# A change to a kernel

A Trainium2 kernel in Tile. Each change is traced through the code before it is run; then its result is given, and at the end why.

## The inputs

From the reference program:

~~~python
D_MODEL = 2048
BATCH = 1
SEQ = 256
DEPTH = 1
A_HEADS = 8
A_EXPAND = 128
A_HEAD_V = 128
A_WIDTH = A_HEADS * A_EXPAND
A_CHUNK = 16
B_GROUPS = ((128, 1), (512, 4), (2048, 16))
B_HEADS_PER_GROUP = 4
B_HEADS = B_HEADS_PER_GROUP * len(B_GROUPS)
B_HEAD_DIM = 64
B_WIDTH = B_HEADS * B_HEAD_DIM
B_OUT = B_HEADS_PER_GROUP * B_HEAD_DIM
C_WIDTH = 768
C_KERNEL = 31
REL_BUCKETS = 32
REL_MAX_DIST = 2048
D_FF = 4 * D_MODEL
N_BRANCH = 3
IN_SPLITS = (A_WIDTH, A_WIDTH, A_HEADS * A_HEAD_V, A_HEADS * A_HEAD_V,
             B_WIDTH, B_WIDTH, B_WIDTH, C_WIDTH, C_WIDTH)
IN_WIDTH = sum(IN_SPLITS)
EPS = 1e-6
MASK_VALUE = -1e30
TINY = 1e-30
CTX_LEN = 256
GRID_W = 64
MIX_WIDTH = D_MODEL
MLSTM_HEAD_DIM = 128
MLSTM_HEADS = (MIX_WIDTH // 2) // MLSTM_HEAD_DIM
MLSTM_WIDTH = MLSTM_HEADS * MLSTM_HEAD_DIM
MLSTM_CHUNK = 128
DIFF_V_DIM = 128
DIFF_QK_DIM = DIFF_V_DIM // 2
DIFF_HEADS = (MIX_WIDTH - MLSTM_WIDTH) // DIFF_V_DIM
DIFF_WIDTH = DIFF_HEADS * DIFF_V_DIM
def setup_inputs(seed=0):
    out = dict(first_inputs(seed))
    for name, value in second_inputs(seed + 1).items():
        if name != "x":
            out[name + "_2"] = value
    return out
def setup_inputs(seed=0):
    import zlib
    import numpy as np
    out = dict(_drawn_inputs(seed))
    spreads = {}
    factors = {'rel_bias': 3.021,
     'mix_norm_pre': 4.448,
     'mix_norm_post': 5.625,
     'b_gate': 8.0,
     'hgrn_norm_w': 7.965,
     'conv_b': 8.0,
     'conv_ln_g': 7.338,
     'conv_ln_b': 43.084,
     'mlp_norm_pre': 5.333,
     'mlp_norm_post': 5.621,
     'g_pre_mix_2': 4.424,
     'g_post_mix_2': 4.104,
     'conv_qk_b_2': 64.0,
     'g_mlstm_2': 6.732,
     'lambda_q1_2': 64.0,
     'lambda_k1_2': 64.0,
     'lambda_q2_2': 8.0,
     'lambda_k2_2': 8.0,
     'g_diff_2': 12.138,
     'g_pre_ffn_2': 3.035,
     'g_post_ffn_2': 4.204,
     'conv_ffn_b_2': 8.0}
    for name, (base, spread) in spreads.items():
        noise = np.random.default_rng([zlib.crc32(name.encode()), seed]).standard_normal(out[name].shape)
        drawn = base * np.exp(spread * noise) if base else spread * noise
        out[name] = __import__('jax').numpy.asarray(drawn.astype(out[name].dtype))
    for name, factor in factors.items():
        out[name] = (out[name] * factor).astype(out[name].dtype)
    return out
~~~

## The kernel

This version passes the check below. Parts that the changes do not touch are left out, as marked.

~~~python
import math
from collections import deque
from contextlib import ExitStack
import numpy as np
import concourse.bacc as _bacc
import concourse.bass as bass
import concourse.tile as tile
from concourse import mybir
from concourse.bass_utils import run_bass_kernel_spmd as _run
from concourse._compat import with_exitstack
F32 = mybir.dt.float32
F32R = mybir.dt.float32r
I32 = mybir.dt.int32
AF = mybir.ActivationFunctionType
ALU = mybir.AluOpType
AX = mybir.AxisListType
PSUM = bass.MemoryType.PSUM
DRAM = bass.MemoryType.DRAM
P = 128
D = 2048
KD = D // P
T = 256
EPS = 1e-6
TINY = 1e-30
NEG = -1e30
FIRST = 10_000_000
N_S, N_X = 57, 12
RATES = (0.4, 0.4, 0.7, 0.2)
A_HEADS, A_W = 8, 1024
B_GROUPS = ((128, 1), (512, 4), (2048, 16))
B_SLOTS, B_HD, B_W = 4, 64, 768
C_W, C_K = 768, 31
REL_BUCKETS, REL_MAX_DIST = 32, 2048
OFF_AQ, OFF_AF, OFF_AI, OFF_AG = 0, 1024, 2048, 3072
OFF_BQ, OFF_BV, OFF_CA, OFF_CG = 4096, 5632, 6400, 7168
D_FF = 8192
M_HEADS, M_HD, M_W = 8, 128, 1024
OFF_MQ, OFF_MK, OFF_MV, OFF_MO, OFF_MG = 0, 1024, 2048, 3072, 4096
OFF_DQ, OFF_DK, OFF_DV = 4128, 5152, 6176
D_HEADS, D_QK, D_V = 8, 64, 128
GRID_W, ROPE_BASE = 64, 10000.0
D_FF_2 = 5632
LAM_INIT = 0.8 - 0.6 * math.exp(0.0)
HG_LEVELS = (1, 2, 4, 8, 16, 32)
def _constants():
    i = np.arange(P)
    ident = np.eye(P, dtype=np.float32)
    anti = np.ascontiguousarray(ident[::-1])
    upper = (i[:, None] <= i[None, :]).astype(np.float32)
    rot = np.zeros((P, P), np.float32)
    for p in range(P):
        if (p % 32) < 16:
            rot[p + 16, p] = -1.0
        else:
            rot[p - 16, p] = 1.0
    cst = np.concatenate([ident, anti, upper, rot], axis=1)
    parts = []
    for m in HG_LEVELS:
        tq = np.array([b * 2 * m + m + e for b in range(64 // m) for e in range(m)])
        same = (i[:, None] // (2 * m)) == (tq[None, :] // (2 * m))
        parts.append((same & ((i[:, None] % (2 * m)) < m)).astype(np.float32))
    hmask = np.concatenate(parts, axis=1)
    row = np.repeat(np.arange(T // GRID_W, dtype=np.float32), GRID_W)
    col = np.tile(np.arange(GRID_W, dtype=np.float32), T // GRID_W)
    nf = D_QK // 4
    inv = (np.float32(ROPE_BASE) ** (-np.arange(nf, dtype=np.float32) / np.float32(nf))).astype(np.float32)
    ang = np.stack([row[:, None] * inv, col[:, None] * inv], axis=1)
    ang = np.stack([ang, ang], axis=2).reshape(T, D_QK).astype(np.float32)
    trig = np.concatenate([np.tile(np.cos(ang).T, (2, 1)), np.tile(np.sin(ang).T, (2, 1))], axis=1)
    d = np.arange(512) - 256
    dist = np.maximum(d, 0)
    exact = REL_BUCKETS // 2
    with np.errstate(divide="ignore"):
        lg = np.log(np.maximum(dist, 1).astype(np.float32) / np.float32(exact)) / np.float32(
            math.log(REL_MAX_DIST / exact)) * np.float32(REL_BUCKETS - exact)
    large = exact + lg.astype(np.int32)
    bucket = np.where(dist < exact, dist, np.clip(large, exact, REL_BUCKETS - 1))
    onehot = np.zeros((REL_BUCKETS + 1, 3, 512), np.float32)
    for g, (window, dil) in enumerate(B_GROUPS):
        ok = (d >= 0) & (d % dil == 0) & (d // dil <= window // dil)
        for e in range(512):
            onehot[bucket[e] if ok[e] else REL_BUCKETS, g, 511 - e] = 1.0
    i, j = i[:, None], i[None, :]
    tri = np.concatenate([i >= j, i > j, i < j], axis=1).astype(np.float32)
    return {"k_cst": cst, "k_trig": trig.astype(np.float32), "k_tri": tri, "k_hmask": hmask,
            "k_onehot": onehot.reshape(REL_BUCKETS + 1, 3 * 512)}
class _Net:
    def __init__(self, ctx, tc, I):
        self.tc, self.nc, self.I = tc, tc.nc, I
        pool = lambda name, **kw: ctx.enter_context(tc.tile_pool(name=name, bufs=1, **kw))
        self.const = pool("const")
        self.wp = pool("wp")
        self.dp = pool("dp")
        self.ps = pool("ps", space=PSUM)
        self.dr = pool("dr", space=DRAM)
        self.n = 0
        self.marks = []
        self.bg = deque()
        self.rate, self.count = 0.0, 0.0
    def nm(self, s):
        self.n += 1
        return f"{s}{self.n}"
    def mark(self, label):
        self.marks.append((self.n, label))
    def load(self, dst, src):
        self.tc.keep_in_program_order(self.nc.sync.dma_start(dst, src))
    def keep(self, shape, name, dt=F32):
        return self.const.tile(shape, dt, tag=name, name=name)
    def S(self, name, shape=(P, 2, T), dt=F32):
        return self.dp.tile(list(shape), dt, tag="S", bufs=N_S, name=self.nm(name))
    def S_list(self, name, n, shape=(P, 2, T), dt=F32):
        return [self.S(name, shape, dt) for _ in range(n)]
    def X(self, name, shape=(P, 2, T), dt=F32):
        return self.dp.tile(list(shape), dt, tag="X", bufs=N_X, name=self.nm(name))
    def small(self, name, shape, bufs=12):
        return self.dp.tile(list(shape), F32, tag="sm", bufs=bufs, name=self.nm(name))
    def mp(self, name, shape=(P, 512), dt=F32):
        return self.ps.tile(list(shape), dt, tag="mp", bufs=4, name=self.nm(name))
    def acc(self, name, shape=(P, 2, T)):
        return self.ps.tile(list(shape), F32, tag="acc", bufs=4, name=self.nm(name))
    def split(self, hi, lo, x):
        self.nc.scalar.activation(hi, x, AF.Copy)
        self.nc.vector.tensor_tensor(lo, x, hi, op=ALU.subtract)
    def tick(self):
        self.count += self.rate
        while self.bg and self.count >= 1.0:
            self.count -= 1.0
            self.bg.popleft()[1]()
        if not self.bg:
            self.count = 0.0
    def need(self, label):
        while any(l == label for l, _ in self.bg):
            self.bg.popleft()[1]()
    def weights(self, w, r0, c0, ncol, nk=2):
        tc, nc = self.tc, self.nc
        with tc.high_priority(offset=FIRST):
            raw = self.wp.tile([P, nk, ncol], F32, tag="raw", bufs=5, name=self.nm("raw"))
            wh = self.wp.tile([P, nk, ncol], F32R, tag="wh", bufs=3, name=self.nm("wh"))
            wl = self.wp.tile([P, nk, ncol], F32R, tag="wl", bufs=3, name=self.nm("wl"))
            nc.sync.dma_start(raw, w[r0:r0 + nk * P, c0:c0 + ncol].rearrange("(k p) n -> p k n", p=P))
            self.split(wh, wl, raw)
        self.tick()
        return wh, wl
    @staticmethod
    def at(x, k):
        return x[k // 2][:, k % 2, :] if isinstance(x, (list, tuple)) else x[:, k, :]
    def col_product(self, w, r0, c0, ncol, acts, evac, nk=KD):
        self.col_products([(w, r0, c0, ncol, evac)], acts, range(nk // 2))
    def col_products(self, jobs, acts, order=range(KD // 2)):
        nc = self.nc
        banks = {}
        order = list(order)
        for u in order:
            for j, (w, r0, c0, ncol, evac) in enumerate(jobs):
                nm = ncol // P
                wh, wl = self.weights(w, r0 + u * 2 * P, c0, ncol)
                for a, (xh, xl) in enumerate(acts):
                    for b in range((nm + 1) // 2):
                        if u == order[0]:
                            banks[j, a, b] = self.acc("ca")
                        ms = range(2 * b, min(2 * b + 2, nm))
                        for kk in range(2):
                            k = 2 * u + kk
                            for m in ms:
                                po = banks[j, a, b][:, m % 2, :]
                                cs = slice(m * P, m * P + P)
                                first = u == order[0] and kk == 0 and m == ms[0]
                                last = u == order[-1] and kk == 1 and m == ms[-1]
                                nc.tensor.matmul(po, wh[:, kk, cs], self.at(xh, k), start=first, stop=False)
                                nc.tensor.matmul(po, wh[:, kk, cs], self.at(xl, k), start=False, stop=False)
                                nc.tensor.matmul(po, wl[:, kk, cs], self.at(xh, k), start=False, stop=last)
        for (j, a, b), ps in banks.items():
            with self.tc.high_priority(offset=FIRST // 2):
                jobs[j][4](a, b, ps)
    def row_product(self, w, r0, c0, ncol, acts, evac, order=range(KD // 2)):
        nc = self.nc
        order = list(order)
        banks = [[self.acc("ra", (P, ncol)) for _ in range(2)] for _ in acts]
        for u in order:
            wh, wl = self.weights(w, r0 + u * 2 * P, c0, ncol)
            for a, (xh, xl) in enumerate(acts):
                for t in range(2):
                    ts = slice(t * P, t * P + P)
                    for kk in range(2):
                        k = 2 * u + kk
                        po = banks[a][t]
                        first, last = u == order[0] and kk == 0, u == order[-1] and kk == 1
                        h, l = self.at(xh, k)[:, ts], self.at(xl, k)[:, ts]
                        nc.tensor.matmul(po, h, wh[:, kk, :], start=first, stop=False)
                        nc.tensor.matmul(po, h, wl[:, kk, :], start=False, stop=False)
                        nc.tensor.matmul(po, l, wh[:, kk, :], start=False, stop=last)
        for a in range(len(acts)):
            for t in range(2):
                with self.tc.high_priority(offset=FIRST // 2):
                    evac(a, t, banks[a][t])
    def setup(self):
        nc, I = self.nc, self.I
        cst = self.keep([P, 4 * P], "cst")
        nc.sync.dma_start(cst, I["k_cst"])
        self.ident, self.anti, self.upper, self.rot = (cst[:, i * P:(i + 1) * P] for i in range(4))
        self.ones = self.keep([P, P], "ones")
        nc.vector.memset(self.ones, 1.0)
        self.eps = self.keep([P, 1], "eps")
        nc.vector.memset(self.eps, EPS)
    def pack(self, name, rows):
        nc = self.nc
        n = sum(r.shape[0] for r in rows)
        st = self.X("pk", (P, P))
        out = self.keep([P, n], name)
        o = 0
        for r in rows:
            self.load(st[o:o + r.shape[0], :], r)
            o += r.shape[0]
        ps = self.mp("pk", (P, P))
        nc.tensor.transpose(ps[:, :n], st[:n, :], self.ident[:n, :n])
        nc.vector.tensor_copy(out, ps[:, :n])
        res, o = [], 0
        for r in rows:
            res.append(out[:, o:o + r.shape[0]])
            o += r.shape[0]
        return res
    @staticmethod
    def rows(v):
        return v.rearrange("o (r c) -> (o r) c", c=P)
    def ada_block(self, w, c0, cs, finish, now):
        nc = self.nc
        accs = []
        def unit(u):
            def go():
                if u == 0:
                    for _ in cs:
                        accs.append(self.wp.tile([P, 512], F32, tag="aa", bufs=2, name=self.nm("aa")))
                src = w[u * 2 * P:(u + 1) * 2 * P, c0:c0 + 512].rearrange("(k p) n -> p k n", p=P)
                if now:
                    raw = [self.S("ab", (P, 512)) for _ in range(2)]
                    for kk in range(2):
                        nc.sync.dma_start(raw[kk], src[:, kk, :])
                else:
                    tl = self.wp.tile([P, 2, 512], F32, tag="ar", bufs=2, name=self.nm("ar"))
                    nc.sync.dma_start(tl, src)
                    raw = [tl[:, kk, :] for kk in range(2)]
                for cc, a in zip(cs, accs):
                    for kk in range(2):
                        k = 2 * u + kk
                        if k == 0:
                            nc.vector.tensor_scalar(a, raw[kk], cc[:, k:k + 1], None, op0=ALU.mult)
                        else:
                            nc.vector.scalar_tensor_tensor(a, raw[kk], cc[:, k:k + 1], a, op0=ALU.mult, op1=ALU.add)
                if u == KD // 2 - 1:
                    finish(accs)
            return go
        return [unit(u) for u in range(KD // 2)]
    def queue(self, label, units, now=False):
        for u in units:
            if now:
                u()
            else:
                self.bg.append((label, u))
# ... lines 259 to 263 left out
                def finish(accs, b=b, i=i):
                    s = slice(b * 4, b * 4 + 4)
                    bs = bias[:, (part + i) * KD + b * 4:(part + i) * KD + b * 4 + 4]
                    for a, dst in zip(accs, dests):
                        ps = self.mp("ad", (P, 4))
                        for j in range(4):
                            nc.tensor.matmul(ps[:, j:j + 1], a[:, j * P:(j + 1) * P], self.ones[:, 0:1],
                                             start=True, stop=True)
                        d = dst[1 - i][:, s]
                        nc.vector.tensor_tensor(d, ps, bs, op=ALU.add)
                        if i:
                            nc.vector.scalar_tensor_tensor(d, d, 1.0, pre[:, s], op0=ALU.add, op1=ALU.mult)
                self.queue(label, self.ada_block(w, (part + i) * D + b * 512, cs, finish, now), now)
    def ada_rows(self, label, w, part, bias, post, c):
# ... lines 278 to 280 left out
            def finish(accs, b=b):
                cb = part * D + b * 512
                ps = self.mp("ag", (P, 512))
                nc.tensor.matmul(ps, self.ones, accs[0], start=True, stop=True)
                bb, pp = self.X("abb", (P, 512)), self.X("app", (P, 512))
                self.load(bb, bias[:, cb:cb + 512].broadcast_to([P, 512]))
                self.load(pp, post[:, b * 512:b * 512 + 512].broadcast_to([P, 512]))
                out[b] = self.S("gw", (P, 512))
                nc.vector.tensor_tensor(out[b], ps, bb, op=ALU.add)
                nc.vector.tensor_tensor(out[b], out[b], pp, op=ALU.mult)
            self.queue(label, self.ada_block(w, part * D + b * 512, [c], finish, False))
        return out
    def spread(self, cols, n, name):
        nc = self.nc
        ps = self.mp(name, (P, n * P))
        for j in range(n):
            dg = self.X("dg", (P, P))
            nc.vector.tensor_scalar(dg, self.ident, cols[:, j:j + 1], None, op0=ALU.mult)
            nc.tensor.matmul(ps[:, j * P:(j + 1) * P], self.ones, dg, start=True, stop=True)
        return ps
    def rstd_cols(self, groups, count):
        nc = self.nc
        n = len(groups)
        ps = self.mp("ss", (P, n))
        for j, g in enumerate(groups):
            for i, a in enumerate(g):
                nc.tensor.matmul(ps[:, j:j + 1], a, self.ones[:, 0:1], start=(i == 0), stop=(i == len(g) - 1))
        sd = self.small("sd", (P, n))
        nc.scalar.activation(sd, ps, AF.Sqrt, bias=self.eps, scale=1.0 / count)
        r = self.small("rs", (P, n))
        nc.vector.reciprocal(r, sd)
        return r
    def rstd_rows(self, ss, count):
        nc = self.nc
        r = self.small("rr", (P, 1))
        nc.vector.tensor_reduce(r, ss, axis=AX.X, op=ALU.add)
        nc.scalar.activation(r, r, AF.Sqrt, bias=self.eps, scale=1.0 / count)
        nc.vector.reciprocal(r, r)
        return r
    def load_rows(self, src):
        x = [[self.S("x", (P, 512)) for _ in range(4)] for _ in range(2)]
        for t in range(2):
            for n in range(4):
                self.load(x[t][n], src[t * P:(t + 1) * P, n * 512:(n + 1) * 512])
        return x
    def store_rows(self, dst, x):
        for t in range(2):
            for n in range(4):
                self.nc.sync.dma_start(dst[t * P:(t + 1) * P, n * 512:(n + 1) * 512], x[t][n])
    def squares(self, x):
        ss = [self.small("ss", (P, 4)) for _ in range(2)]
        for t in range(2):
            for n in range(4):
                self.square_sum(x[t][n], ss[t][:, n:n + 1])
        return ss
    def square_sum(self, x, out):
        junk = self.X("sq", (P, 512))
        self.nc.scalar.activation(junk, x, AF.Square, accum_out=out)
# ... lines 339 to 362 left out
    def post_norm(self, y, ss, x, out=None):
        nc = self.nc
        s2 = [self.small("s2", (P, 4)) for _ in range(2)]
        for t in range(2):
            r = self.rstd_rows(ss[t], D)
            for n in range(4):
                nc.vector.scalar_tensor_tensor(x[t][n], y[t][n], r, x[t][n], op0=ALU.mult, op1=ALU.add)
                if out is None:
                    self.square_sum(x[t][n], s2[t][:, n:n + 1])
                else:
                    nc.sync.dma_start(out[t * P:(t + 1) * P, n * 512:(n + 1) * 512], x[t][n])
        return s2
    def project(self, w, act, order, gw):
        nc = self.nc
        y = [[None] * 4 for _ in range(2)]
        ss = [self.small("ys", (P, 4)) for _ in range(2)]
        for n in range(4):
            def evac(a, t, ps):
                self.square_sum(ps, ss[t][:, n:n + 1])
                y[t][n] = self.S("y", (P, 512))
                nc.vector.tensor_tensor(y[t][n], ps, gw[n], op=ALU.mult)
            self.row_product(w, 0, n * 512, 512, [act], evac, order)
        return y, ss
    def down(self, w, g, G, u, y, ss, gw):
        nc = self.nc
        for n in range(4):
            def evac(a, t, ps):
                if g == 0:
                    y[t][n] = self.S("y", (P, 512))
                    nc.scalar.activation(y[t][n], ps, AF.Copy)
                    return
                nc.vector.tensor_tensor(y[t][n], ps, y[t][n], op=ALU.add)
                if g == G - 1:
                    self.square_sum(y[t][n], ss[t][:, n:n + 1])
                    nc.vector.tensor_tensor(y[t][n], y[t][n], gw[n], op=ALU.mult)
            self.row_product(w, g * 1024, n * 512, 512, [u], evac, range(len(u[0])))
    def conv_columns(self, act):
        nc = self.nc
        w = self.I["w_in"][0]
        sg, u = [None] * 3, [None] * 3
        def gate(b0):
            def evac(a, b, ps):
                sg[b0 + b] = self.S("sg")
                nc.scalar.activation(sg[b0 + b], ps, AF.Sigmoid)
            return evac
        def glu(b0):
            def evac(a, b, ps):
                u[b0 + b] = self.S("u")
                nc.vector.tensor_tensor(u[b0 + b], ps, sg[b0 + b], op=ALU.mult)
            return evac
        self.col_products([(w, 0, OFF_CG, 512, gate(0)), (w, 0, OFF_CA, 512, glu(0))], [act])
        self.col_product(w, 0, OFF_CG + 512, 256, [act], gate(2))
        self.col_product(w, 0, OFF_CA + 512, 256, [act], glu(2))
        return u
    def conv_mix(self, u):
        nc = self.nc
        KC = C_W // P
        y = [self.S("cy") for _ in range(3)]
        for j in range(C_K):
            tap = C_K - 1 if j == 0 else j - 1
            s = C_K - 1 - tap
            for ct in range(KC):
                ui, yi = u[ct // 2][:, ct % 2, :], y[ct // 2][:, ct % 2, :]
                wc = self.conv_w[tap][:, ct:ct + 1]
                if j == 0:
                    nc.vector.tensor_scalar(yi, ui, wc, self.conv_b[:, ct:ct + 1], op0=ALU.mult, op1=ALU.add)
                else:
                    nc.vector.scalar_tensor_tensor(yi[:, s:], ui[:, :T - s], wc, yi[:, s:], op0=ALU.mult, op1=ALU.add)
        def total(tiles, scale, func, bias):
            ps = self.mp("cs", (P, 2))
            for t in range(2):
                for ct in range(KC):
                    nc.tensor.matmul(ps[:, t:t + 1], tiles[ct // 2][:, ct % 2, t * P:(t + 1) * P],
                                     self.ones[:, 0:1], start=(ct == 0), stop=(ct == KC - 1))
            c = self.small("cc", (P, 2))
            nc.scalar.activation(c, ps, func, bias=bias, scale=scale)
            return c
        mean = self.spread(total(y, 1.0 / C_W, AF.Copy, 0.0), 2, "cm")
        sq = []
        for i in range(3):
            for e in range(2):
                nc.vector.tensor_tensor(y[i][:, e, :], y[i][:, e, :], mean, op=ALU.subtract)
            q = self.X("cq")
            nc.scalar.activation(q, y[i], AF.Square)
            sq.append(q)
        sd = total(sq, 1.0 / C_W, AF.Sqrt, self.eps)
        rs = self.small("crs", (P, 2))
        nc.vector.reciprocal(rs, sd)
        R = self.spread(rs, 2, "cR")
        yc = self.S_list("yc", 3, dt=F32R), self.S_list("yc", 3, dt=F32R)
        for ct in range(KC):
            z = self.X("cz", (P, T))
            nc.vector.tensor_tensor(z, y[ct // 2][:, ct % 2, :], R, op=ALU.mult)
            nc.scalar.activation(z, z, AF.Silu, bias=self.ln_b[:, ct:ct + 1], scale=self.ln_g[:, ct:ct + 1])
            self.split(self.at(yc[0], ct), self.at(yc[1], ct), z)
        return yc
    def attn_bias(self):
        nc, I = self.nc, self.I
        H = 3 * B_SLOTS
        oh = self.X("oh", (REL_BUCKETS + 1, 512))
        tab = self.keep([REL_BUCKETS + 1, H], "tab")
        nc.vector.memset(tab, NEG)
        nc.sync.dma_start(tab[:REL_BUCKETS, :], I["rel_bias"])
        self.bias_dram = self.dr.tile([H, 512], F32, name="bias_dram")
        for g in range(3):
            if g:
                oh = self.X("oh", (REL_BUCKETS + 1, 512))
            self.load(oh, I["k_onehot"][:, g * 512:(g + 1) * 512])
            ps = self.mp("bt", (P, 512))
            nc.tensor.matmul(ps[:B_SLOTS, :], tab[:, g * B_SLOTS:(g + 1) * B_SLOTS], oh, start=True, stop=True)
            sb = self.X("bt", (B_SLOTS, 512))
            nc.scalar.activation(sb, ps[:B_SLOTS, :], AF.Copy)
            nc.sync.dma_start(self.bias_dram[g * B_SLOTS:(g + 1) * B_SLOTS, :], sb)
    def attn_columns(self, act):
        nc = self.nc
        w = self.I["w_in"][0]
        qk = [None] * 6
        v = {}
        def put(c):
            def evac(a, b, ps):
                i = 2 * c + b
                qk[i] = self.S("qk")
                nc.scalar.activation(qk[i], ps, AF.Copy, scale=B_HD ** -0.5 if i < 3 else 1.0)
            return evac
        def put_v(c, ncol):
            def evac(a, t, ps):
                v[c, t] = self.S("av", (P, ncol))
                nc.scalar.activation(v[c, t], ps, AF.Copy)
            return evac
        for c in range(3):
            self.col_product(w, 0, OFF_BQ + c * 512, 512, [act], put(c))
        self.row_product(w, 0, OFF_BV, 512, [act], put_v(0, 512))
        self.row_product(w, 0, OFF_BV + 512, 256, [act], put_v(1, 256))
        return qk, v
    def attn_mix(self, qk, v):
        nc = self.nc
        yb = self.S_list("yb", 1, dt=F32R), self.S_list("yb", 1, dt=F32R)
        po = None
        for j in range(B_SLOTS):
            bias = self.X("bi0", (P, 2, T)), self.X("bi1", (P, 1, T))
            for g in range(3):
                h = g * B_SLOTS + j
                src = self.bias_dram[h:h + 1, :]
                self.load(bias[g // 2][:, g % 2, :],
                          bass.AP(tensor=src.tensor, offset=src.offset, ap=[[1, P], [1, T]]))
            if j % 2 == 0:
                po = self.mp("ao", (P, T))
            pr = slice((j % 2) * 64, (j % 2) * 64 + 64)
            for t in range(2):
                n = (t + 1) * P
                ps = [self.mp("as", (P, 2, n)), self.mp("as", (P, 1, n))]
                lg = [self.X("al", (P, 2, n)), self.X("al", (P, 1, n))]
                mx = self.small("am", (P, 2))
                for i in range(2):
                    for g in range(2 * i, min(2 * i + 2, 3)):
                        h = g * B_SLOTS + j
                        hp = slice((h % 2) * 64, (h % 2) * 64 + 64)
                        q, k = qk[h // 4], qk[3 + h // 4]
                        e = (h // 2) % 2
                        nc.tensor.matmul(ps[i][:, g % 2, :], q[hp, e, t * P:(t + 1) * P], k[hp, e, :n],
                                         start=True, stop=False)
                        nc.tensor.matmul(ps[i][:, g % 2, :], self.anti, bias[i][:, g % 2, T - n:],
                                         start=False, stop=True)
                    nc.vector.tensor_reduce(mx[:, i:i + 1], ps[i], axis=AX.XY, op=ALU.max)
                nm = self.small("an", (P, 1))
                nc.vector.tensor_tensor(nm, mx[:, 0:1], mx[:, 1:2], op=ALU.max)
                nc.vector.tensor_scalar(nm, nm, -1.0, None, op0=ALU.mult)
                z = self.small("az", (P, 2))
                for i in range(2):
                    nc.scalar.activation(lg[i], ps[i], AF.Exp, bias=nm, accum_out=z[:, i:i + 1])
                r = self.small("ar", (P, 1))
                nc.vector.tensor_tensor(r, z[:, 0:1], z[:, 1:2], op=ALU.add)
                nc.vector.reciprocal(r, r)
                for i in range(2):
                    nc.vector.tensor_scalar(lg[i], lg[i], r, None, op0=ALU.mult)
                blocks = [(g, s) for g in range(3) for s in range(t + 1)]
                for c in range(0, len(blocks), 4):
                    grp = blocks[c:c + 4]
                    pt = self.mp("at", (P, 4, P))
                    for i, (g, s) in enumerate(grp):
                        nc.tensor.transpose(pt[:, i, :], lg[g // 2][:, g % 2, s * P:(s + 1) * P], self.ident)
                    st = self.X("ap", (P, 4, P))
                    nc.scalar.activation(st[:, :len(grp), :], pt[:, :len(grp), :], AF.Copy)
                    for i, (g, s) in enumerate(grp):
                        h = g * B_SLOTS + j
                        vt = v[0, s][:, h * 64:h * 64 + 64] if h < 8 else v[1, s][:, (h - 8) * 64:(h - 7) * 64]
                        nc.tensor.matmul(po[pr, t * P:(t + 1) * P], vt, st[:, i, :],
                                         start=(c == 0 and i == 0), stop=(c + i == len(blocks) - 1))
            if j % 2 == 1:
                z = self.X("ab", (P, T))
                nc.scalar.activation(z, po, AF.Copy)
                self.split(self.at(yb[0], j // 2), self.at(yb[1], j // 2), z)
        return yb
    def hgrn_bounds(self, logits):
        nc = self.nc
        n = A_W // P
        k = lambda s: self.keep([P, n], s)
        one, lb, om, la, l1, du = k("hg1"), k("hglb"), k("hgom"), k("hgla"), k("hgl1"), k("hgdu")
        nc.vector.tensor_tensor(one, logits, logits, op=ALU.subtract)
        nc.scalar.activation(one, one, AF.Exp)
        nc.vector.reciprocal(lb, one)
        nc.vector.tensor_tensor(one, one, lb, op=ALU.mult)
        nc.vector.tensor_tensor(lb, one, one, op=ALU.subtract)
        nc.vector.tensor_scalar(lb, lb, 0.0, None, op0=ALU.max)
        nc.vector.tensor_scalar(om, lb, -1.0, 1.0, op0=ALU.mult, op1=ALU.add)
        nc.vector.tensor_scalar(la, lb, TINY, float(2.0 ** 60), op0=ALU.add, op1=ALU.mult)
        nc.scalar.activation(la, la, AF.Ln)
        nc.vector.tensor_scalar(la, la, -60.0 * math.log(2.0), None, op0=ALU.add)
        nc.scalar.activation(l1, om, AF.Ln)
        nc.vector.tensor_tensor(du, l1, la, op=ALU.subtract)
        self.hg = dict(om=om, la=la, l1=l1, du=du)
    def hgrn_columns(self, act, grp):
        nc = self.nc
        w = self.I["w_in"][0]
        q, f, og, v = [None] * 2, [None] * 2, [None] * 2, [None] * 2
        def put(dst, func):
            def evac(a, b, ps):
                dst[b] = self.S("hq")
                nc.scalar.activation(dst[b], ps, func)
            return evac
        c = grp * 512
        self.col_product(w, 0, OFF_AF + c, 512, [act], put(f, AF.Copy))
        self.col_product(w, 0, OFF_AQ + c, 512, [act], put(q, AF.Silu))
        def put_v(a, t, ps):
            v[t] = self.S("hv", (P, 512))
            nc.scalar.activation(v[t], ps, AF.Copy)
        self.row_product(w, 0, OFF_AI + c, 512, [act], put_v)
        self.col_product(w, 0, OFF_AG + c, 512, [act], put(og, AF.Silu))
        return q, f, og, v
    def hgrn_pair(self, cols, grp, pr, ya):
        nc = self.nc
        q, z, og, v = cols[0][pr], cols[1][pr], cols[2][pr], cols[3]
        h0 = 4 * grp + 2 * pr
        hg = self.hg
        X = self.X
# ... lines 598 to 615 left out
        ps = self.mp("hd", (P, 2, 2, P))
# ... lines 617 to 627 left out
        for li, m in enumerate((1, 2, 4, 8, 16, 32, 64, 128)):
# ... lines 629 to 631 left out
            K = Kb[li % 2]
            eq = X("he", (P, 2, 2 * nb, m))
            nc.scalar.activation(eq[:, 0], P4[:, :, 1, :], AF.Exp)
            Q = X("hQ", (P, 2 * nb, m))
# ... lines 636 to 646 left out
            Qf = Q.rearrange("p b m -> p (b m)")
            ps = self.mp("hl", (P, 4, 64))
            if m < 128:
                for e in range(2):
                    for t in range(2):
                        i = 2 * e + t
                        nc.tensor.matmul(ps[:, i, :], K[:, e, t * P:(t + 1) * P], Qf[:, i * 64:i * 64 + 64],
                                         start=True, stop=True)
            if m < 64:
                for i in range(4):
                    o = A4[:, i, :].rearrange("p (b two m) -> p b two m", two=2, m=m)[:, :, 1, :]
                    mk = self.hmask[li].bitcast(I32).rearrange("p (b m) -> p b m", m=m)
                    nc.vector.copy_predicated(o, mk, ps[:, i, :].rearrange("p (b m) -> p b m", m=m))
            elif m == 64:
                nc.scalar.activation(A4[0:64, :, 64:128], ps[0:64], AF.Copy)
            else:
                pc = ps.rearrange("p a c -> p (a c)")
                for e in range(2):
                    nc.tensor.matmul(pc[:, e * P:(e + 1) * P], K[:, e, 0:P], Qf[:, e * P:(e + 1) * P],
                                     start=True, stop=True)
                ax = X("hx", (P, 2, P))
                nc.scalar.activation(ax, pc, AF.Copy)
        ps = self.mp("ho", (P, 2, T))
        for e in range(2):
            vs = slice((2 * pr + e) * P, (2 * pr + e + 1) * P)
            nc.tensor.matmul(ps[:, e, 0:P], v[0][:, vs], AT[:, e, 0:P], start=True, stop=True)
            nc.tensor.matmul(ps[:, e, P:T], v[0][:, vs], ax[:, e, :], start=True, stop=False)
            nc.tensor.matmul(ps[:, e, P:T], v[1][:, vs], AT[:, e, P:T], start=False, stop=True)
        sq = X("hs")
        nc.scalar.activation(sq, ps, AF.Square)
        o = X("hn")
        nc.scalar.activation(o, ps, AF.Identity, scale=self.hg_norm[:, 0:1])
        rc = self.rstd_cols([[sq[:, e, t * P:(t + 1) * P]] for e in range(2) for t in range(2)], P)
        R = self.spread(rc, 4, "hR")
        nc.vector.tensor_tensor(o, o, og, op=ALU.mult)
        nc.vector.tensor_tensor(o, o, R.rearrange("p (h t) -> p h t", h=2), op=ALU.mult)
        for y in ya:
            y.append(self.S("ya", dt=F32R))
        self.split(ya[0][-1], ya[1][-1], o)
    def branch(self, br, w_out, nk, act, yact, merged, last=None):
        nc = self.nc
        for n in range(4):
            sg = [None, None]
            def gate(a, b, ps):
                sg[b] = self.S("gt")
                for e in range(2):
                    k = br * KD + 4 * n + 2 * b + e
                    nc.scalar.activation(sg[b][:, e, :], ps[:, e, :], AF.Sigmoid, bias=self.b_gate[:, k:k + 1])
            def out(a, b, ps):
                i = 2 * n + b
                if merged[i] is None:
                    merged[i] = self.S("mg")
                    nc.vector.tensor_tensor(merged[i], ps, sg[b], op=ALU.mult)
                    return
                nc.vector.tensor_tensor(sg[b], ps, sg[b], op=ALU.mult)
                nc.vector.tensor_tensor(merged[i], merged[i], sg[b], op=ALU.add)
                if last is not None:
                    for m in last:
                        m.append(self.S("mh", dt=F32R))
                    self.split(last[0][i], last[1][i], merged[i])
            self.col_product(self.I["w_gate"][0], 0, br * D + n * 512, 512, [act], gate)
            self.col_product(w_out, 0, n * 512, 512, [yact], out, nk=nk)
    def first_block(self):
        nc, I, rows = self.nc, self.I, self.rows
        self.setup()
        x = self.load_rows(I["x"][0])
        c1, c2, cx = self.pack("p_c", [rows(I["c"]), rows(I["c_2"]), I["c_ctx_2"].rearrange("(r c) -> r c", c=P)])
        pc = self.keep([P, 3 * KD], "p_ca")
        for i, c in enumerate((c1, c2, cx)):
            nc.scalar.activation(pc[:, i * KD:(i + 1) * KD], c, AF.Silu)
        self.c1, self.c2, self.cx = (pc[:, i * KD:(i + 1) * KD] for i in range(3))
        b_ada, = self.pack("p_ba", [rows(I["b_ada"])])
        pre, self.b_gate, pre2 = self.pack("p_1", [rows(I[k]) for k in ("mix_norm_pre", "b_gate", "mlp_norm_pre")])
        k16 = lambda n: self.keep([P, KD], n)
        ss = self.squares(x)
        A1, sh1, A2, sh2 = k16("A1"), k16("sh1"), k16("A2"), k16("sh2")
        w_ada = I["w_ada"][0]
        self.ada_cols("a", w_ada, b_ada, pre, [self.c1], (0, [(A1, sh1)]), now=True)
        self.ada_cols("b", w_ada, b_ada, pre2, [self.c1], (3, [(A2, sh2)]))
        gw1 = self.ada_rows("b", w_ada, 2, I["b_ada"], I["mix_norm_post"], self.c1)
        act = self.pre_norm(x, ss, A1, sh1)
        cw = I["conv_w"].rearrange("o j (r c) -> (o j r) c", c=P)
        n = 20 * 6
        tap = self.pack("p_cw0", [cw[:n]])[0], self.pack("p_cw1", [cw[n:]])[0]
        self.conv_w = [tap[j // 20][:, (j % 20) * 6:(j % 20) * 6 + 6] for j in range(C_K)]
        self.conv_b, self.ln_g, self.ln_b, lb, self.hg_norm = self.pack("p_cb", [
            rows(I[k]) for k in ("conv_b", "conv_ln_g", "conv_ln_b", "hgrn_lb_logits", "hgrn_norm_w")])
        self.attn_bias()
        self.hgrn_bounds(lb)
        self.rate = RATES[0]
        self.mark("conv cols")
        u = self.conv_columns(act)
        self.mark("conv mix")
        yc = self.conv_mix(u)
        self.mark("attn cols")
        qk, v = self.attn_columns(act)
        self.mark("attn mix")
        yb = self.attn_mix(qk, v)
        hm = self.S("hmask", (P, 64 * len(HG_LEVELS)))
        self.load(hm, I["k_hmask"])
        self.hmask = [hm[:, 64 * i:64 * i + 64] for i in range(len(HG_LEVELS))]
        ya = [], []
        for g in range(2):
            self.mark(f"hgrn cols{g}")
            cols = self.hgrn_columns(act, g)
            self.mark(f"hgrn mix{g}")
            for pr in range(2):
                self.hgrn_pair(cols, g, pr, ya)
        merged = [None] * 8
        self.mark("gate c")
        self.branch(2, I["w_c_out"][0], 6, act, yc, merged)
        self.second_prepare()
        self.mark("gate b")
        self.branch(1, I["w_b_out"][0], 2, act, yb, merged)
        mg = [], []
        self.mark("gate a")
        self.branch(0, I["w_a_out"][0], 8, act, ya, merged, mg)
        self.need("b")
        self.mark("w_o")
        gw2 = self.ada_rows("c", w_ada, 5, I["b_ada"], I["mlp_norm_post"], self.c1)
        self.second_queue()
        x = self.load_rows(I["x"][0])
        y, ss = self.project(I["w_o"][0], mg, range(KD // 2), gw1)
        return x, self.post_norm(y, ss, x), A2, sh2, gw2
    def first_ffn(self, x, ss, A2, sh2, gw2, before_last):
        nc, I = self.nc, self.I
        self.mark("ffn1")
        self.rate = RATES[1]
        act = self.pre_norm(x, ss, A2, sh2)
        y = [[None] * 4 for _ in range(2)]
        ss = [self.small("ys", (P, 4)) for _ in range(2)]
        G = D_FF // 1024
        def up(g):
            uh, ul = [None] * 4, [None] * 4
            for c in range(2):
                def evac(a, b, ps):
                    r = self.X("re")
                    nc.scalar.activation(r, ps, AF.Relu)
                    nc.scalar.activation(r, r, AF.Square)
                    i = 2 * c + b
                    uh[i], ul[i] = self.S("uh", dt=F32R), self.S("ul", dt=F32R)
                    self.split(uh[i], ul[i], r)
                self.col_product(I["w_up"][0], 0, g * 1024 + c * 512, 512, [act], evac)
            return uh, ul
        us = up(0)
        for g in range(G):
            nxt = up(g + 1) if g + 1 < G else None
            if g == G - 1:
                self.need("c")
                before_last()
            self.down(I["w_down"][0], g, G, us, y, ss, gw2)
            us = nxt
        return x, self.post_norm(y, ss, x)
    def diff_lambda(self):
        nc, I = self.nc, self.I
        v = self.X("lv", (P, 4, D_QK))
        for i, n in enumerate(("lambda_q1_2", "lambda_k1_2", "lambda_q2_2", "lambda_k2_2")):
            self.load(v[:, i, :], I[n].broadcast_to([P, D_QK]))
        pr = self.X("lp", (P, 2, D_QK))
        nc.vector.tensor_tensor(pr[:, 0, :], v[:, 0, :], v[:, 1, :], op=ALU.mult)
        nc.vector.tensor_tensor(pr[:, 1, :], v[:, 2, :], v[:, 3, :], op=ALU.mult)
        e = self.small("le", (P, 2))
        nc.vector.tensor_reduce(e, pr, axis=AX.X, op=ALU.add)
        nc.scalar.activation(e, e, AF.Exp)
        self.lam = self.keep([P, 1], "lam")
        nc.vector.tensor_tensor(self.lam, e[:, 0:1], e[:, 1:2], op=ALU.subtract)
        nc.vector.tensor_scalar(self.lam, self.lam, LAM_INIT, None, op0=ALU.add)
    def diff_columns(self, lat, cx, grp):
        nc = self.nc
        w = self.I["w_in_2"][0]
        q, k, v = [None] * 2, [[None] * 2, [None] * 2], [[None] * 2, [None] * 2]
        cos = self.trig[:, 0:T].unsqueeze(1).broadcast_to([P, 2, T])
        sin = self.trig[:, T:2 * T].unsqueeze(1).broadcast_to([P, 2, T])
        def rope(ps, scale):
            o = self.S("dq")
            nc.scalar.activation(o, ps, AF.Copy, scale=scale)
            rt = self.mp("rt", (P, 2, T))
            nc.tensor.matmul(rt.rearrange("p e t -> p (e t)"), self.rot, o.rearrange("p e t -> p (e t)"),
                             start=True, stop=True)
            t = self.X("rp")
            nc.vector.tensor_tensor(t, rt, sin, op=ALU.mult)
            nc.vector.tensor_tensor(o, o, cos, op=ALU.mult)
            nc.vector.tensor_tensor(o, o, t, op=ALU.add)
            return o
        def put_q(a, b, ps):
            q[b] = rope(ps, D_QK ** -0.5)
        def put_k(a, b, ps):
            if a == 0:
                k[1][b] = rope(ps, 1.0)
            else:
                k[0][b] = self.S("dk")
                nc.scalar.activation(k[0][b], ps, AF.Copy)
        def put_v(a, t, ps):
            v[1 - a][t] = self.S("dv", (P, 512))
            nc.scalar.activation(v[1 - a][t], ps, AF.Copy)
        c = grp * 512
        self.col_product(w, 0, OFF_DQ + c, 512, [lat], put_q)
        self.col_product(w, 0, OFF_DK + c, 512, [lat, cx], put_k)
        self.row_product(w, 0, OFF_DV + c, 512, [lat, cx], put_v)
        return q, k, v
    def diff_pair(self, cols, grp, pr, dout):
        nc = self.nc
        q, k, v = cols
        po = self.mp("do", (P, 2, T))
        for e in range(2):
            vs = slice((2 * pr + e) * P, (2 * pr + e + 1) * P)
            for t in range(2):
                ts = slice(t * P, t * P + P)
                p, z = [None, None], self.small("dz", (P, 2))
                for c in range(2):
                    cp = slice(c * D_QK, (c + 1) * D_QK)
                    ps = self.mp("ds", (P, 2, T))
                    for i in range(2):
                        nc.tensor.matmul(ps[:, i, :], q[pr][cp, e, ts], k[i][pr][cp, e, :], start=True, stop=True)
                    nm = self.small("dm", (P, 1))
                    nc.vector.tensor_reduce(nm, ps, axis=AX.XY, op=ALU.max, negate=True)
                    p[c] = self.X("dp")
                    nc.scalar.activation(p[c], ps, AF.Exp, bias=nm, accum_out=z[:, c:c + 1])
                nc.vector.reciprocal(z, z)
                nc.vector.tensor_tensor(z[:, 1:2], z[:, 1:2], self.lam, op=ALU.mult)
# ... lines 867 to 881 left out
        R = self.spread(rc, 4, "dR")
# ... lines 883 to 886 left out
    def conv3(self, out, ps, w, b, c):
        nc = self.nc
        cc = slice(c, c + 1)
        nc.scalar.activation(out, ps, AF.Identity, bias=b[:, cc], scale=w[1][:, cc])
        nc.vector.scalar_tensor_tensor(out[:, 1:], ps[:, :T - 1], w[0][:, cc], out[:, 1:], op0=ALU.mult, op1=ALU.add)
        nc.vector.scalar_tensor_tensor(out[:, :T - 1], ps[:, 1:], w[2][:, cc], out[:, :T - 1],
                                       op0=ALU.mult, op1=ALU.add)
    def mlstm_gates(self, lat, cx):
        nc, I = self.nc, self.I
        H = M_HEADS
# ... lines 897 to 902 left out
        wh, wl = self.weights(I["w_in_2"][0], 0, OFF_MG, 4 * H, KD)
# ... lines 904 to 924 left out
        ps = self.mp("mF", (P, 4, 2 * H))
# ... lines 926 to 934 left out
        F = self.keep([P, 2, 2 * H], "mF")
# ... lines 936 to 938 left out
        M = self.X("mM", (H, 2, T))
# ... lines 940 to 957 left out
        ps = self.mp("mc", (P, 2, 2 * H))
# ... lines 959 to 966 left out
        ps = self.mp("mn", (P, 2, H))
# ... lines 968 to 972 left out
        ps = self.mp("mw", (H, T))
# ... lines 974 to 982 left out
    def mlstm_columns(self, lat, cx, grp):
        nc = self.nc
        w = self.I["w_in_2"][0]
        q, k, v, og = [None] * 2, [[None] * 2, [None] * 2], [[None] * 2, [None] * 2], [None] * 2
        def conv(ps, c):
            o = self.S("mq")
            for e in range(2):
                self.conv3(o[:, e, :], ps[:, e, :], self.qk_w, self.qk_b, c + e)
            nc.scalar.activation(o, o, AF.Silu)
            return o
        def put_q(a, b, ps):
            q[b] = conv(ps, 4 * grp + 2 * b)
        def put_k(a, b, ps):
            k[a][b] = conv(ps, 8 + 4 * grp + 2 * b)
        def put_v(a, t, ps):
            v[a][t] = self.S("mv", (P, 4, M_HD + 1))
            nc.scalar.activation(v[a][t][:, :, :M_HD], ps.rearrange("p (h e) -> p h e", h=4), AF.Copy)
            nc.vector.memset(v[a][t][:, :, M_HD:], 1.0)
        def put_o(a, b, ps):
            og[b] = self.S("mo")
            nc.scalar.activation(og[b], ps, AF.Sigmoid)
# ... lines 1004 to 1009 left out
    def mlstm_head(self, cols, grp, hi, mout):
        nc = self.nc
        q, k, v, og = cols
        H, h = M_HEADS, 4 * grp + hi
        b, e = hi // 2, hi % 2
# ... lines 1015 to 1025 left out
        for d in range(2):
            j = d * H + h
            A = lambda i: self.mA[:, i, j:j + 1]
# ... lines 1029 to 1077 left out
    def second_prepare(self):
        nc, I, rows = self.nc, self.I, self.rows
        self.b_mod, = self.pack("p_bm", [rows(I["b_mod_2"])])
        self.pre_mix, self.pre_ffn, self.qk_b = self.pack("p_2", [
            rows(I[k]) for k in ("g_pre_mix_2", "g_pre_ffn_2", "conv_qk_b_2")])
        qkw, gm, gd = self.pack("p_3", [I["conv_qk_w_2"].rearrange("o j (r c) -> (o j r) c", c=P),
                                        rows(I["g_mlstm_2"]), rows(I["g_diff_2"])])
        self.qk_w = [qkw[:, i * KD:(i + 1) * KD] for i in range(3)]
        self.g_mlstm = gm
        self.g_diff = self.keep([P, 1], "gdiff")
        nc.vector.tensor_scalar(self.g_diff, gd, 1.0 - LAM_INIT, None, op0=ALU.mult)
        cw = I["conv_ffn_w_2"].rearrange("o j (r c) -> o j r c", c=P)
        self.ff_w = [self.pack(f"p_f{j}", [cw[0, j]])[0] for j in range(3)]
        self.ff_b, = self.pack("p_fb", [rows(I["conv_ffn_b_2"])])
        self.diff_lambda()
    def second_queue(self):
        I, w = self.I, self.I["w_mod_2"][0]
        k16 = lambda n: self.keep([P, KD], n)
        v = self.v2 = {n: k16("v2" + n) for n in ("A1", "sh1", "cA", "csh", "A2", "sh2")}
        self.ada_cols("d", w, self.b_mod, self.pre_mix, [self.c2, self.cx],
                      (0, [(v["A1"], v["sh1"]), (v["cA"], v["csh"])]))
        v["gw1"] = self.ada_rows("e", w, 2, I["b_mod_2"], I["g_post_mix_2"], self.c2)
        self.ada_cols("e", w, self.b_mod, self.pre_ffn, [self.c2], (3, [(v["A2"], v["sh2"])]))
        v["gw2"] = self.ada_rows("f", w, 5, I["b_mod_2"], I["g_post_ffn_2"], self.c2)
    def context(self):
        self.need("d")
        x = self.load_rows(self.I["ctx_2"][0])
        self.cx_act = self.pre_norm(x, self.squares(x), self.v2["cA"], self.v2["csh"])
    def second_mix(self, x, xs):
        nc, I, v2 = self.nc, self.I, self.v2
        self.mark("second")
        lat = self.pre_norm(x, xs, v2["A1"], v2["sh1"])
        x_dram = self.dr.tile([T, D], F32, name="x_dram")
# ... lines 1111 to 1114 left out
        dout, mout = ([], []), ([], [])
        self.mark("diff cols")
        self.rate = RATES[2]
        cols = self.diff_columns(lat, cx, 0)
        for g in range(2):
            if g:
                cols = self.diff_columns(lat, cx, 1)
            self.mark("diff mix")
            for pr in range(2):
                self.diff_pair(cols, g, pr, dout)
            if g == 0:
                self.mark("mgates")
                self.mlstm_gates(lat, cx)
        for g in range(2):
            self.mark("mlstm cols")
            cols = self.mlstm_columns(lat, cx, g)
            self.mark("mlstm mix")
            for hi in range(4):
                if hi % 2 == 0:
                    for m in mout:
                        m.append(self.S("mout", dt=F32R))
                self.mlstm_head(cols, g, hi, mout)
        self.need("e")
        self.mark("w_out2")
        act = mout[0] + dout[0], mout[1] + dout[1]
        x = self.load_rows(x_dram)
        y, ss = self.project(I["w_out_2"][0], act, (4, 5, 6, 7, 0, 1, 2, 3), v2["gw1"])
        return x, self.post_norm(y, ss, x)
    def second_ffn(self, x, xs, out):
        nc, I, v2 = self.nc, self.I, self.v2
        self.mark("ffn2")
        self.rate = RATES[3]
        act = self.pre_norm(x, xs, v2["A2"], v2["sh2"])
# ... lines 1148 to 1150 left out
        KF = D_FF_2 // P
        def up(c):
            g, uh, ul = [None] * 2, [None] * 2, [None] * 2
            def gate(a, b, ps):
                g[b] = self.X("fg")
                for e in range(2):
                    self.conv3(g[b][:, e, :], ps[:, e, :], self.ff_w, self.ff_b, 4 * c + 2 * b + e)
                nc.scalar.activation(g[b], g[b], AF.Silu)
            def val(a, b, ps):
                t = self.X("fv")
                for e in range(2):
                    self.conv3(t[:, e, :], ps[:, e, :], self.ff_w, self.ff_b, KF + 4 * c + 2 * b + e)
                nc.vector.tensor_tensor(t, t, g[b], op=ALU.mult)
                uh[b], ul[b] = self.S("uh", dt=F32R), self.S("ul", dt=F32R)
                self.split(uh[b], ul[b], t)
# ... lines 1166 to 1168 left out
        def ups(g):
            r = [up(c) for c in range(2 * g, min(2 * g + 2, D_FF_2 // 512))]
            return [t for u in r for t in u[0]], [t for u in r for t in u[1]]
        G = (D_FF_2 // 512 + 1) // 2
# ... lines 1173 to 1180 left out
@with_exitstack
def tile_two_blocks(ctx: ExitStack, tc: tile.TileContext, ins: dict, out: bass.AP):
    net = _Net(ctx, tc, ins)
    r = net.first_block()
    x, xs = net.first_ffn(*r, before_last=net.context)
    x, xs = net.second_mix(x, xs)
    net.second_ffn(x, xs, out)
_INS = ["x", "c", "rel_bias", "hgrn_lb_logits", "w_ada", "b_ada", "mix_norm_pre", "mix_norm_post", "w_in", "w_gate",
# ... lines 1189 to 1193 left out
def kernel(**inputs):
# ... lines 1195 to 1198 left out
    aps = {n: nc.dram_tensor(n, a.shape, mybir.dt.from_np(a.dtype), kind="ExternalInput").ap()
# ... lines 1200 to 1202 left out
    out = nc.dram_tensor("out", (T, D), F32, kind="ExternalOutput").ap()
    with tile.TileContext(nc, schedule_with_timeline_sim=True) as tc:
        tile_two_blocks(tc, ins, out)
    r = _run(nc, [arrays], core_ids=[0])
    return r.results[0]["out"].reshape(1, T, D)
~~~

## The check

Each version is built for the chip and then run in the instruction-level simulator with its race detector on. The run must end, and the outputs must be finite and agree with the reference within bounds. A version can fail by a data race, a semaphore race, a deadlock, NaN or inf, wrong values, a read of memory that it has not written, or a refusal by the build. The simulator fills memory that was never written with NaN and refuses most reads of bytes that still belong to an earlier tile. Tile gives a tile its slot at its first write; tiles of one tag take their slots in the order in which the code first writes them, while other ready work may be reordered; a deadlock over slots is found when the kernel is built.

## Change 1, to the kernel above

~~~diff
--- before.py
+++ after.py
@@ -24,7 +24,7 @@
 TINY = 1e-30
 NEG = -1e30
 FIRST = 10_000_000
-N_S, N_X = 57, 12
+N_S, N_X = 52, 12
 RATES = (0.4, 0.4, 0.7, 0.2)
 A_HEADS, A_W = 8, 1024
 B_GROUPS = ((128, 1), (512, 4), (2048, 16))
@@ -134,7 +134,7 @@
     def weights(self, w, r0, c0, ncol, nk=2):
         tc, nc = self.tc, self.nc
         with tc.high_priority(offset=FIRST):
-            raw = self.wp.tile([P, nk, ncol], F32, tag="raw", bufs=5, name=self.nm("raw"))
+            raw = self.wp.tile([P, nk, ncol], F32, tag="raw", bufs=4, name=self.nm("raw"))
             wh = self.wp.tile([P, nk, ncol], F32R, tag="wh", bufs=3, name=self.nm("wh"))
             wl = self.wp.tile([P, nk, ncol], F32R, tag="wl", bufs=3, name=self.nm("wl"))
             nc.sync.dma_start(raw, w[r0:r0 + nk * P, c0:c0 + ncol].rearrange("(k p) n -> p k n", p=P))
@@ -481,7 +481,7 @@
         def put(c):
             def evac(a, b, ps):
                 i = 2 * c + b
-                qk[i] = self.S("qk")
+                qk[i] = self.dp.tile([P,2,T], F32, tag="QK", bufs=6, name=self.nm("qk"))
                 nc.scalar.activation(qk[i], ps, AF.Copy, scale=B_HD ** -0.5 if i < 3 else 1.0)
             return evac
         def put_v(c, ncol):
~~~

### Trace

1. Hunks in order.
 - `N_S, N_X = 57, 12` becomes `52, 12`. Tag "S" of pool `dp` loses five slots.
 - `raw` goes from `bufs=5` to `bufs=4`. Tag "raw" of `wp` loses one 4096-byte slot.
 - `qk[i]` leaves tag "S" for a new tag "QK" with `bufs=6` and shape `[P,2,T]`.

2. Space. An "S" slot holds its largest tile, `mv` at (P, 4, 129), which is 2064 bytes before padding. Five such slots and 4096 bytes of `raw` go; six "QK" tiles of 2048 bytes come. The pool total shrinks, so this is no question of room.

3. "QK" in use. `put(c)` has `i = 2 * c + b` with c in 0..2 and b in 0..1, so six tiles in all for six slots, never recycled. Each is written whole by `nc.scalar.activation(qk[i], ps, ...)` under that name before `attn_mix` reads `qk[h // 4]` and `qk[3 + h // 4]`. The writer is ScalarE from PSUM to SBUF, as legal as before. Closed.

4. "raw" with four slots. Each `weights` call loads `raw`, and `split` reads it into `wh` and `wl`. Both readers finish without any later `raw`, so four slots only cost prefetch depth. Closed.

5. Can 52 "S" slots hold the first block? `act` is 16 tiles (KD=16, two per tile by `at`, hi and lo).
 - Attention: act 16, yc 6, av 4, yb 2 = 28, now without `qk`.
 - Gate c: act 16, yc 6, yb 2, ya 8, merged 8, sg 2 = 42.
 - Gate a, n=3: act 16, ya 8, mg 16, two remaining merged, sg 2, gw1 4 = 48.

 All are under 52.

6. First FFN, a middle trip of g: x 8, act 16, y 8, `us` 8, `nxt` 8 and gw2 4 make exactly 52. The second block's `gw1` is not yet among them: its first tile comes with queued unit 104. `project` pops about 12 units and `up(7)` ends near unit 102. This fits with nothing to spare. The inside of `pre_norm` is left out, so its temporaries are not counted.

7. Second mix: which "S" tiles must stay to the end of the columns?
 - `lat` is 16 tiles and `cx` is 16, as two `acts` of `col_product`. Both are passed again to `mlstm_columns(lat, cx, g)` for g=1, so neither is released during g=0.
 - `v2["gw1"]` is 4. Its units end at 128. About 115 are popped by the end of the first FFN, and the 48 weight calls of `diff_columns` at rate 0.7 add over 30. Its reader is `project` after both loops.
 - `dout` is 8: four pairs, hi and lo, since `act = mout[0] + dout[0]` needs eight tiles with half from each. Its reader is that same `project`.

 Before any mLSTM tile, 16 + 16 + 4 + 8 = 44 slots are therefore held. The `mlstm_columns` calls are partly left out, but the tile allocations are printed.

8. `mlstm_columns` for g=0 adds `q` 2, `k` 4, `v` 4 and `og` 2, which is 12 tiles, all through `self.S` (names "mq", "mv", "mo"). The total is 56. The old 57 slots cover that; 52 cover only eight of the twelve.

9. Could something release a slot meanwhile? The first `mlstm_head` takes `cols`, whose streams `k[a]`, `v[a]` and gate `og` come from this call. Whatever the order of the four products, the four tiles written last lack slots. If `og` is last, two `v` tiles and both `og` tiles are missing. If `v` is last, all four `v` tiles are missing. Any other order leaves other needed tiles out. Head 0 needs `v` of every position, and its q, k and gate of block 0, and nothing in the printed lines lets a head finish with four of the twelve absent. `lat` and `cx` wait for the g=1 columns, whose evacuations take "S" slots after these in code order. `dout` and `gw1` wait for `project`, behind the heads. The left-out lines are not counted at all, so the total is a lower bound.

10. Does the seeming trade compensate? Six `qk` slots are added for the attention phase alone, where demand was never the peak. After `attn_mix` those six "QK" slots stand idle and no "S" request can take them. The peak in step 8 contains no `qk` tile, so it is not lowered by the move.

11. The diff stage is also tight: 36 + 10 columns + 4 `dout` ahead of the first pair of g=1 is 50. The later mLSTM stage needs no such margin to fail.

12. Forecast. No race or bad operand follows from the "QK" or "raw" edits. The "S" demand of 56 against 52 is fixed by program structure, on every schedule, with each holder waiting for work behind the missing slots. The slot allocation should end in a cycle found at the build: a deadlock. The remaining doubt is in the left-out lines of `mlstm_head` and `second_mix`.

Verdict before the run: it deadlocks (chance of passing: 7 in 100).

### Result

The version deadlocked.

~~~text
DeadlockException: Deadlock detected!
Tile ar3890_24427 (needed by I-24428, InstDMACopy from kernel.py::240) is waiting for a slot of tag 'ar' of pool 'wp' (bufs=2); all of that tag's slots are held by ar3879_24329, ar3886_24393.
Tile aa3878_24328 (needed by I-24331, InstTensorScalarPtr from kernel.py::246) is waiting for a slot of tag 'aa' of pool 'wp' (bufs=2); all of that tag's slots are held by aa3699_22981, aa3821_23710.
Tile mv3679_22859 (needed by I-22861, InstMemset from kernel.py::1000) is waiting for a slot of tag 'S' of pool 'dp' (bufs=52); all of that tag's slots are held by dout3275_20001, dout3276_20002, dout3324_20153, dout3325_20154, dout3518_21647, dout3519_21648, dout3567_21799, dout3568_21800, gw2863_17856, gw3008_18438, gw3133_19017, gw3204_19655, hh2935_18172, hh2939_18184, hh2945_18200, hh2949_18212, hh2955_18228, hh2959_18240, hh2965_18256, hh2969_18268, hh3065_18692, hh3069_18704, hh3075_18720, hh3079_18732, hh3085_18748, hh3089_18760, hh3095_18776, hh3099_18788, hl2936_18173, hl2940_18185,  [cut]
Tile wh3697_22976 (needed by I-22979, InstActivation from kernel.py::122) is waiting for a slot of tag 'wh' of pool 'wp' (bufs=3); all of that tag's slots are held by wh3683_22869, wh3688_22901, wh3692_22935.
Tile ca3686_22887 (needed by I-22888, InstMatmult from kernel.py::169) is waiting for a slot of tag 'acc' of pool 'ps' (bufs=4); all of that tag's slots are held by ca3685_22874, ra3644_22588, ra3645_22589, ra3646_22590.
Tile raw3712_23108 (needed by I-23111, InstDMACopy from kernel.py::140) is waiting for a slot of tag 'raw' of pool 'wp' (bufs=4); all of that tag's slots are held by raw3696_22975, raw3701_23010, raw3704_23040, raw3708_23074.
If the tiles on a line above must be live at the same time, raise bufs= for their tag or give some of them another tag.
  line 1204, in kernel: with tile.TileContext(nc, schedule_with_timeline_sim=True) as tc:
~~~

## Trying a fix

Steps 7 to 10 found this: mv3679 waits on "S" with `bufs=52`; the cut list shows eight `dout`, four `gw` and many `hh`/`hl` tiles, in line with the 44 held. The repair needs slots for twelve column tiles plus `mout`; idle "QK" exactly fits the six "mq".

~~~diff
--- before.py
+++ after.py
@@ -25,5 +25,5 @@
 NEG = -1e30
 FIRST = 10_000_000
-N_S, N_X = 52, 12
+N_S, N_X = 53, 12
 RATES = (0.4, 0.4, 0.7, 0.2)
 A_HEADS, A_W = 8, 1024
@@ -986,5 +986,5 @@
         q, k, v, og = [None] * 2, [[None] * 2, [None] * 2], [[None] * 2, [None] * 2], [None] * 2
         def conv(ps, c):
-            o = self.S("mq")
+            o = self.dp.tile([P, 2, T], F32, tag="QK", bufs=6, name=self.nm("mq"))
             for e in range(2):
                 self.conv3(o[:, e, :], ps[:, e, :], self.qk_w, self.qk_b, c + e)
~~~

With "mq" in "QK", g=0 holds, of the counted tiles, 44 + 4 `mv` + 2 `mo` + 2 `mout` = 52; after head 1 one `mo` goes, and the next two `mout` make 53 counted ones. Group 1's "mq" wait only for group 0's heads. Against the starting kernel, four "S" slots and one `raw` slot, at least 12352 bytes, pay for 12288. The second FFN's estimated 52 also fits. Left-out allocations and zero spare at 53 are the risk; a pass is likely. Chance of passing: 84 in 100.

The patched version passed the check.

The run confirms that the patched version builds without a deadlock and passes; it was not run on a chip. The patch cures the fault and keeps the smaller "S" and `raw` and the "QK" tag, giving up one of the five "S" slots taken. "after head 1 one `mo` goes" and "zero spare at 53" guess at left-out lines of `mlstm_head`, and the pass does not prove those counts. Neither hunk was tested alone.

## Why change 1 failed

The rule comes from the code and the message: a slot returns only after the tile's last access, so tiles whose readers wait behind a missing slot cannot supply it. Before the change, 57 "S" slots covered the 56 tiles of step 8. The two `mout` of the first head would make 58, so some release or reuse in left-out lines likely helped there. In the patched version the `q` and `k` tiles of the first group's columns use slots whose former readers, in `attn_mix`, are long past; those of the second group wait for the first group's heads.

On a chip. The build stops while the instructions are being ordered, so no program exists and nothing reaches a chip.

The trace in hindsight. The forecast was right; steps 7 and 8 decided it, with 44 held tiles plus 12 against 52, and they hold. The recounts agree: 32 + 64 + 8 = 104 queued units to the first `gw1`, and 48 weight calls at 0.7.

Step 9's order and head needs, and step 6's `pre_norm`, rested on left-out lines. The result bears on the order: `v` precedes a later `ca` product, likely `og`. The names suggest that `mv3679` is the second `mv`, since `ra3644` to `ra3646` are still held. With `q` and `k` first that is 44 + 6 + 1 = 51 tiles, so a holder beyond the counted ones is likely, as step 9 allowed.

Step 10 saw that the "QK" slots stand idle; giving them to "mq" is what the patched version does. The tight diff stage of step 11 and the first FFN did not stop the build first, and the patched version passes them with 53 slots.

To carry over. When a change lowers a tag's `bufs` and moves some of its tiles to a new tag, count the live tiles at the tag's peak, holding every tile whose last reader comes later. Tiles moved away help only if they are live at that peak.
